# A change to a kernel

A Trainium2 kernel in Tile. Each change is traced through the code before it is run; then its result is given, and at the end why.

## The inputs

From the reference program:

~~~python
D_MODEL = 1024
BATCH = 1
SEQ = 256
DEPTH = 2
HEAD_DIM = 64
ROPE_THETA = 10000.0
NORM_EPS = 1e-6
NEG_INF = -1e30
D_FF = 4 * D_MODEL
Q_BLOCK = 128
MAX_POS_OFFSET = 4096
MLA_HEADS = 8
MLA_Q_RANK = 384
MLA_KV_RANK = 256
MLA_NOPE = 64
MLA_ROPE = 32
MLA_V = 64
DIL_CONFIGS = ((128, 1), (512, 4), (2048, 16))
DIL_GROUPS = len(DIL_CONFIGS)
DIL_HEADS = 4
DIFF_HEADS = 4
DIFF_DIM = 64
MOBA_HEADS = 8
MOBA_BLOCK = 256
MOBA_TOPK = 3
MOBA_Q_CHUNK = 32
N_EVEN = (DEPTH + 1) // 2
N_ODD = DEPTH // 2
EVEN_IN = MLA_Q_RANK + MLA_KV_RANK + MLA_ROPE + 3 * DIL_GROUPS * DIL_HEADS * HEAD_DIM
EVEN_OUT = MLA_HEADS * MLA_V + DIL_HEADS * HEAD_DIM
ODD_IN = 3 * DIFF_HEADS * 2 * DIFF_DIM + 3 * MOBA_HEADS * HEAD_DIM
ODD_OUT = DIFF_HEADS * 2 * DIFF_DIM + MOBA_HEADS * HEAD_DIM
DEPTH_2 = 1
GRID_W = 64
CTX_LEN = 256
MIX_WIDTH = D_MODEL // 2
GQA_HEADS = MIX_WIDTH // HEAD_DIM
GQA_KV_HEADS = GQA_HEADS // 4
NA_HEADS = MIX_WIDTH // HEAD_DIM
NA_WIN_ROWS = 8
N_BRANCHES = 4
def setup_inputs(seed=0):
    out = dict(first_inputs(seed))
    for name, value in second_inputs(seed + 1).items():
        if name != "x":
            out[name + "_2"] = value
    return out
def setup_inputs(seed=0):
    import zlib
    import numpy as np
    out = dict(_drawn_inputs(seed))
    spreads = {}
    factors = {'mla_q_lat_norm': 8.0,
     'mla_kv_lat_norm': 5.971,
     'mla_q_norm': 6.568,
     'mla_k_norm': 5.599,
     'dil_q_norm': 8.0,
     'dil_k_norm': 8.0,
     'diff_q_norm': 4.539,
     'diff_k_norm': 8.0,
     'diff_subln': 3.087,
     'moba_q_norm': 8.0,
     'moba_k_norm': 8.0,
     'norm1_g_2': 8.0,
     'q_norm_g_2': 8.0,
     'k_norm_g_2': 8.0,
     'na_rpb_2': 64.0,
     'conv_b_2': 64.0,
     'conv_norm_g_2': 62.477,
     'final_norm_g_2': 8.284,
     'norm2_g_2': 8.0,
     'router_bias_2': 4.167}
    for name, (base, spread) in spreads.items():
        noise = np.random.default_rng([zlib.crc32(name.encode()), seed]).standard_normal(out[name].shape)
        drawn = base * np.exp(spread * noise) if base else spread * noise
        out[name] = __import__('jax').numpy.asarray(drawn.astype(out[name].dtype))
    for name, factor in factors.items():
        out[name] = (out[name] * factor).astype(out[name].dtype)
    return out
~~~

## The kernel

This version passes the check below. Parts that the changes do not touch are left out, as marked.

~~~python
import math
from contextlib import ExitStack
import numpy as np
import concourse.bass as bass
import concourse.tile as tile
from concourse import mybir
from concourse._compat import with_exitstack
F32 = mybir.dt.float32
F32R = mybir.dt.float32r
I32 = mybir.dt.int32
AF = mybir.ActivationFunctionType
ALU = mybir.AluOpType
AX = mybir.AxisListType
PSUM = bass.MemoryType.PSUM
P = 128
EPS = 1e-6
BIG = 3.0e38
NEG = -1e30
D = 1024
S = 256
NE = 16
EVEN_COLS = [(672 + 384 * i, 1056 + 384 * i) for i in (4, 5, 0, 1, 2, 3)]
ODD_COLS = [(512 * i, 512 * i + 512) for i in range(6)]
FILL = [[6] * 8, [4, 4, 4, 4, 4, 4, 0, 0]]
LAST_T = 4
FORCE = [("A1", "A2"), ("A1", "A2")]
LATE = [4]*6
PACE_DIFF = ()
PACE_MOBA = ()
PACE_MLA = ()
# ... lines 31 to 37 stand in the diff
ROPE_POOL = 1
R_POOL = 0
OTHERS = 4
REST = 2
SHARE = 4
SPLIT_NORM = 1
PRE = ()
XADD = ()
ROOMS = ["hi"] * 5 + ["A5", "ada"]
FIRST_ROOMS = ["A4", "A5", "ada"] + ["hi"] * 5 + ["A2"]
AHEAD = ((0, 0, 0, 0, 1, 1, 1, 1), (1, 1, 1, 1, 1, 1, 1, 1))
EXTRA = [(), ("A4",), ("A4",), (), (), ()]
GATE = [((2,2),(1,1)), ((),()), ((2,2),(1,1)), ((),())]
FILL_FIRST = [3, 3, 0, 0, 0, 1]
FILL_DIL = [0, 2, 3, 0]
POOL_EVEN = ()
PT = 1
# ... lines 55 to 61 stand in the diff
COLS_1024 = [(0, 512), (512, 1024)]
PE_COLS = [(512, (0, 1024)), (256, (512, 1536)), (256, (768, 1792))]
def units(K, cols, inner=1):
    us = [(k0, min(k0 + 512, K), c0, c1) for c0, c1 in cols for k0 in range(0, K, 512)]
    return us if inner else sorted(us)
def even_units():
    return [(k, k + P, 0, 672) for k in range(0, D, P)] + units(D, EVEN_COLS)
def pack(w, us):
    out = []
    for k0, k1, c0, c1 in us:
        b = w[k0:k1, c0:c1].reshape((k1 - k0) // P, P, c1 - c0)
        out.append(b.transpose(1, 0, 2).reshape(-1))
    return np.concatenate(out)
GQ, GK, GV, NQ, NK, NV, FU, CU, GL = 0, 512, 640, 768, 1280, 1792, 2304, 2816, 3840
MERGE = (2, 0, 3, 1)
HALF = list(range(0, 64, 2)) + list(range(1, 64, 2))
IN2_ORDER = (
    [GK + 64 * h + d for h in range(2) for d in HALF] + list(range(GV, GV + 128))
    + [GQ + 64 * h + d for h in range(8) for d in HALF]
    + list(range(CU, CU + 1024)) + list(range(NK, NK + 512)) + list(range(NV, NV + 512))
    + list(range(NQ, NQ + 512)) + list(range(FU, FU + 512))
    + [GL + D * n + c for n in MERGE for c in range(D)]
)
IN2_COLS = [(0, 256)] + [(256 + 512 * i, 768 + 512 * i) for i in range(15)]
GAINS = [("mla_q_lat_norm", 384), ("mla_kv_lat_norm", 256), ("mla_q_norm", 96), ("mla_k_norm", 96),
         ("dil_q_norm", 64), ("dil_k_norm", 64), ("diff_q_norm", 64), ("diff_k_norm", 64),
         ("diff_subln", 128), ("moba_q_norm", 64), ("moba_k_norm", 64), ("diff_lambda", 256),
         ("q_norm_g_2", 64), ("k_norm_g_2", 64), ("router_bias_2", 16)]
GOFF = {}
_o = 0
for _n, _w in GAINS:
    GOFF[_n] = (_o, _w)
    _o += _w
NGAIN = _o
NGAIN1 = GOFF["q_norm_g_2"][0]
def constants():
    q = np.arange(P)[:, None]
    k = np.arange(S)[None, :]
    rel = q + P - k
    ok = [rel >= 0, (rel >= 0) & (rel <= 128), (rel >= 0) & (rel % 4 == 0), (rel >= 0) & (rel % 16 == 0)]
    masks = np.stack([np.where(m, 0.0, NEG) for m in ok], 1)
    t = np.arange(S)
    f = invf()[32:]
    ang = np.concatenate([np.float32(t // 64)[:, None] * f, np.float32(t % 64)[:, None] * f], 1).astype(np.float64)
    ax = np.stack([np.cos(ang), np.sin(ang)], 1).reshape(2, P, 2, 32).transpose(1, 0, 2, 3)
    parts = [
        np.eye(P),
        np.broadcast_to(invf(), (P, 48)),
        (np.arange(P)[:, None] % 32 == 0) & (np.arange(P)[:, None] // 64 == np.arange(2)[None, :]),
        masks.reshape(P, 1024),
        (np.arange(P)[:, None] < np.arange(P)[None, :]) * 1.0,
        np.broadcast_to(np.arange(P), (P, P)),
        ax.reshape(P, 128),
        np.broadcast_to(16.0 - np.arange(16), (P, 16)),
        np.arange(P)[:, None],
        np.arange(P)[:, None] % NE == np.arange(NE)[None, :],
    ]
    return np.concatenate([np.asarray(x, np.float32) for x in parts], 1)
CONST_W = 128 + 1024 + 128 + 128 + 128 + 16 + 1 + 16 + 48 + 2
def invf():
    return np.array(INVF, np.uint32).view(np.float32)
INVF = [
    0x3f800000, 0x3f3ff911, 0x3f0ff59a, 0x3ed7e89b, 0x3ea1e89b, 0x3e72d424, 0x3e361887, 0x3e088d77,
    0x3dcccccd, 0x3d99940e, 0x3d6655c3, 0x3d2cba15, 0x3d0186e2, 0x3cc24350, 0x3c91ad39, 0x3c5a7bf1,
    0x3c23d70a, 0x3bf5b9b0, 0x3bb8449c, 0x3b8a2e77, 0x3b4f3e37, 0x3b1b690d, 0x3ae91528, 0x3aaec98e,
    0x3a83126f, 0x3a44948c, 0x3a136a16, 0x39dd1726, 0x39a5cb5f, 0x3978a814, 0x393a7753, 0x390bd472,
    0x3f800000, 0x3f0ff59a, 0x3ea1e89b, 0x3e361887, 0x3dcccccd, 0x3d6655c3, 0x3d0186e2, 0x3c91ad39,
    0x3c23d70a, 0x3bb8449c, 0x3b4f3e37, 0x3ae91528, 0x3a83126f, 0x3a136a16, 0x39a5cb5f, 0x393a7753,
]
def dft():
    def cs(n):
        a = 2 * np.pi * np.outer(np.arange(n), np.arange(n)) / n
        return np.cos(a) / math.sqrt(n), np.sin(a) / math.sqrt(n)
    cl, sl = cs(S)
    cg, sg = cs(P)
    big = np.concatenate([cl, sl], 1).reshape(2, P, 512).transpose(1, 0, 2).reshape(P, 1024)
    return np.concatenate([big, cg, -sg], 1).astype(np.float32)
def lay_out(i):
    a = {k: np.asarray(v) for k, v in i.items()}
    ft = lambda v: np.ascontiguousarray(v.reshape(-1, P).T)
# ... lines 142 to 194 left out
    def next(self):
        k0, k1, c0, c1 = self.us[self.at]
        n = (k1 - k0) // P * (c1 - c0)
        ap = bass.AP(tensor=self.ap.tensor, offset=self.ap.offset + self.off, ap=[[n, P], [1, n]])
        self.at += 1
        self.off += n * P
        return ap, (k1 - k0) // P, c1 - c0
class Block:
# ... lines 203 to 210 left out
    def slot(self, tag, shape, dt=F32):
        return self.T(shape, tag, 1, dt)
# ... lines 213 to 272 left out
    def proj(self, *args):
        for _ in self.proj_steps(*args):
            pass
# ... lines 276 to 321 left out
    def weave(self, main, side, gemv=(), pace=()):
        gemv, pace = iter(gemv), iter(pace)
        for _ in main:
# ... lines 325 to 327 left out
            if n:
                self.fill(n)
        for _ in side:
            pass
        self.fill(sum(gemv))
# ... lines 333 to 344 left out
    def gemv(self, *args, **kw):
        for _ in self.gemv_steps(*args, **kw):
            pass
    def later(self, *args, **kw):
        self.todo.append(self.gemv_steps(*args, **kw))
    def fill(self, n):
        with self.tc.issue_after(self.last.ins):
            for _ in range(n):
                while self.todo and next(self.todo[0], None) is None:
                    self.todo.pop(0)
    def gemv_steps(self, block, row, mod, js, tiles=(), bias=True, pool=()):
# ... lines 356 to 360 left out
        for j, wt in zip(js, tiles):
            load(j, wt)
        for j in js:
# ... lines 364 to 368 left out
            for r, m in zip(row, mod):
# ... lines 370 to 640 left out
    def first_columns(self):
        nc, A = self.nc, self.A
        V = nc.vector
        tiles = [[[self.slot(s, [P, 2 * D])] for s in ("O0", "O1", "A1", "A0")]]
# ... lines 645 to 647 left out
        xnT = self.slot("A2", [P, 8, S])
# ... lines 649 to 669 left out
        for (w, (c0, _)), ts in zip(PE_COLS, tiles):
# ... lines 671 to 691 left out
    def trig(self, pos, inv):
# ... lines 693 to 696 left out
        tt = iter(range(8))
# ... lines 698 to 767 left out
    def even(self):
# ... lines 769 to 775 left out
        ck = self.slot("A1", [P, 2, 2, S], F32R)
# ... lines 777 to 796 left out
        qT, kT = self.slot("A2", [P, 8, S]), self.slot("A3", [P, 8, S])
# ... lines 798 to 835 left out
        for c in range(2):
# ... lines 837 to 839 left out
            self.fill(FILL_FIRST[c])
        for c in range(2):
            self.proj(su, 384, [(cq[:, 0], cq[:, 1], 0), (cq[:, 0], cq[:, 1], P)], q_evac(c))
            self.fill(FILL_FIRST[2 + c])
        sk = Stream(A["ukv"], units(256, COLS_1024))
        for c in range(2):
            self.proj(sk, 256, [(ck[:, 0], ck[:, 1], 0), (ck[:, 0], ck[:, 1], P)], kv_evac(c))
            self.fill(FILL_FIRST[4 + c])
# ... lines 848 to 851 left out
        dq, dk = self.slot("A0", [P, 6, S]), self.slot("A1", [P, 6, S])
# ... lines 853 to 864 left out
        def dilated():
# ... lines 866 to 885 left out
            last = iter(())
            for h0 in range(0, 4, 2):
                ss = []
                for i in range(2):
                    s = self.slot(("A2", "A3", "H0", "H1")[h0 + i], [P, 2048])[:, :9 * P]
# ... lines 891 to 915 left out
            for _ in last:
                pass
# ... lines 918 to 923 left out
    def causal(self, H, qk, v, scale, oT, k0, rooms=(None, None), tag=lambda: "po"):
# ... lines 925 to 939 left out
        last = iter(())
# ... lines 941 to 955 left out
        for _ in tail:
# ... lines 957 to 981 left out
    def mlp(self, l):
# ... lines 983 to 1004 left out
        for c in range(8):
# ... lines 1006 to 1011 left out
            if c == 0:
                self.out_T(self.first[0], (ah, al), 0, 0)
                pend = (c, ah, al)
                self.fill(FILL[l][c])
# ... lines 1016 to 1037 left out
            self.fill(FILL[l][c])
# ... lines 1039 to 1056 left out
    def odd(self):
# ... lines 1058 to 1080 left out
        q1, v1 = self.slot("A0", [P, 2, 4, S]), self.slot("A1", [P, 2, 512])
        q2, v2 = self.slot("A2", [P, 2, 4, S]), self.slot("A3", [P, 2, 512])
        oT = (self.slot("O0", [P, 8, S], F32R), self.slot("O1", [P, 8, S], F32R))
        def difference():
# ... lines 1085 to 1109 left out
            last = iter(())
# ... lines 1111 to 1142 left out
        for g in (qk_(("diff_q_norm", "diff_k_norm"), q1), val(v1)):
            for _ in g:
                pass
        side = side()
        for _ in difference_whole():
            next(side, None)
        out = self.out_proj(Stream(A["odd_out"], units(D, COLS_1024, 0)), 8, oT)
        for _ in moba:
# ... lines 1151 to 1192 left out
    def mixer(self):
# ... lines 1194 to 1226 left out
        def attend(scores, v, y):
# ... lines 1228 to 1239 left out
            last = iter(())
# ... lines 1241 to 1256 left out
            for _ in last:
                pass
# ... lines 1259 to 1286 left out
        nkT = self.slot("A1", [P, 4, 512])
        zz = self.slot("A2", [P, 2, 4, S])
# ... lines 1289 to 1335 left out
        for _ in range(OTHERS):
            next(side)
        self.flush()
        fills = iter(FILL_GQA)
        for _ in attend(gqa, lambda h, b: gv[:, b, h // 4 * 64:h // 4 * 64 + 64], y0):
            self.fill(next(fills, 0))
            for _ in range(EARLY_CONV if ready else 0):
                next(cv, None)
            next(side, None)
        for _ in side:
            pass
        nv, u = nvs[0], us[0]
        y2, y1 = [self.slot(s, [P, 2, 4, S], F32R) for s in ("A4", "A0")]
        fl = self.load(A["dft"][:, :1024]).rearrange("p (t f) -> p t f", t=2)
        fg = self.load(A["dft"][:, 1024:])
        for g in range(4):
            ps = self.ps()
            for t in range(2):
                nc.tensor.matmul(ps, u[:, t, g * P:g * P + P], fl[:, t], start=t == 0, stop=t == 1)
            a = self.w()
            nc.scalar.copy(a, ps)
            p2 = self.ps()
            nc.tensor.matmul(p2[:, :S], fg[:, :P], a[:, :S], start=True, stop=False)
            nc.tensor.matmul(p2[:, :S], fg[:, P:2 * P], a[:, S:], start=False, stop=True)
            self.split(y2[:, 0, g], y2[:, 1, g], p2[:, :S])
        def normed(y):
            sq = self.T([P, D], "xn")
            sqv = sq.rearrange("p (c t) -> p c t", c=4)
            nc.scalar.activation(sqv, conv, AF.Square)
            ps = self.ps()
            for t in range(2):
                for n in range(4):
                    nc.tensor.matmul(ps[:, t:t + 1], sqv[:, n, t * P:t * P + P], self.ones[:, :1], start=n == 0, stop=n == 3)
            rc = self.T([P, 2], "rc")
            V.tensor_copy(rc, ps[:, :2])
            self.inv_sqrt(rc, rc, 512)
            r = self.ps()[:, :S]
            for t in range(2):
                nc.tensor.transpose(r[:, t * P:t * P + P], rc[:, t:t + 1].to_broadcast([P, P]), self.ident)
            for n in range(4):
                V.scalar_tensor_tensor(conv[:, n], conv[:, n], self.cols[:, 196 + n:197 + n], r, op0=ALU.mult, op1=ALU.mult)
            e = self.T([P, D], "xn")
            ev = e.rearrange("p (c t) -> p c t", c=4)
            nc.scalar.activation(ev, conv, AF.Tanh, scale=0.5)
            V.scalar_tensor_tensor(conv, ev, 1.0, conv, op0=ALU.add, op1=ALU.mult)
            self.split(y[:, 0], y[:, 1], conv, 0.5)
        sb = Stream(A["branch"], units(512, COLS_1024) * 4)
        m = self.slot("O1", [P, 2, D])
        def merge(n, y):
            for j in range(2):
                es = []
                def f(t, ps, w):
                    e = self.T([P, 512], "es")
                    nc.scalar.activation(e, ps, AF.Tanh, scale=0.5)
                    es.append(e)
                yield from self.proj_steps(st, D, acts, f)
                def f(t, ps, w):
                    v = m[:, t, j * 512:j * 512 + 512]
                    if n == 2:
                        V.scalar_tensor_tensor(v, es[t], 1.0, ps, op0=ALU.add, op1=ALU.mult)
                    else:
                        V.scalar_tensor_tensor(es[t], es[t], 1.0, ps, op0=ALU.add, op1=ALU.mult)
                        V.tensor_tensor(v, v, es[t], ALU.add)
                    if n == 1:
                        self.out_T(v, mT, j * 4, t, 0.5)
                self.proj(sb, 512, [(y[:, 0], y[:, 1], 0), (y[:, 0], y[:, 1], P)], f)
                yield
        def merges():
            yield from merge(2, y2)
            yield from merge(0, y0)
            for _ in cv:
                pass
            y3 = self.slot("A4", [P, 2, 4, S], F32R)
            normed(y3)
            yield
            yield from merge(3, y3)
        side = merges()
        fills = iter(FILL_NA)
        for _ in attend(na, lambda h, b: nv[:, b, h * 64:h * 64 + 64], y1):
            for _ in range(CONV):
                next(cv, None)
            self.fill(next(fills, 0))
            next(side, None)
# ... lines 1419 to 1428 stand in the diff
        so = Stream(A["out2"], units(D, COLS_1024))
        ev = self.add_gated(g1, False)
        self.before_route()
        for j in range(2):
            def f(t, ps, w):
                ev(j)(t, ps, w)
                s = slice(j * 512, j * 512 + 512)
                o = self.xT[:, j * 4:j * 4 + 4, t * P:t * P + P]
                self.to_T(o, self.x[t][:, s], 4, self.copied)
                with self.behind(self.last_copy):
                    self.square(t, j)
                V.tensor_tensor(self.h2[:, t, s], self.x[t][:, s], self.ar[:, s], ALU.mult)
                self.logits(t, range(4 * j, 4 * j + 4))
            self.proj(so, D, [(mT[0], mT[1], 0), (mT[0], mT[1], P)], f)
            if j == 0:
                self.sg = Stream(A["gu"], units(D, COLS_1024) * 16)
                self.units0 = [self.expert_unit(self.sg) for _ in range(2)]
    def copied(self, out, in_):
        self.last_copy = self.nc.scalar.copy(out, in_)
    def before_route(self):
        nc = self.nc
        V = nc.vector
        mod = self.mod[2]
        a2 = self.scale_cols(mod, 32, 184)
        self.ar, self.br = [self.row(c, "crow") for c in (a2, mod[:, 24:32])]
        wr = self.load(self.A["router"])[:, :P].rearrange("p (k e) -> p k e", k=8)
        few = self.T([P, D], "row", 2)
        self.wr = few[:, 640:768].rearrange("p (k e) -> p k e", k=8)
        V.tensor_tensor(self.wr, wr, self.bc(a2, [P, 8, NE], 2), ALU.mult)
        self.small = lambda i, n: few[:, 64 * i:64 * i + n]
        self.small2 = lambda i, n: few[:, 64 * i:64 * i + 2 * n].rearrange("p (t e) -> p t e", t=2)
        ps = self.ps()
        for k in range(8):
            nc.tensor.matmul(ps[:NE, :1], wr[:, k], mod[:, 24 + k:25 + k], start=k == 0, stop=k == 7)
        bw, self.rb = self.small(8, 1), self.small(7, NE)
        nc.scalar.copy(bw[:NE], ps[:NE, :1])
        ps = self.ps()
        nc.tensor.matmul(ps[:, :NE], bw[:NE].to_broadcast([NE, P]), self.ident[:NE, :NE], start=True, stop=True)
        nc.scalar.copy(self.rb, ps[:, :NE])
        self.xT = self.slot("H0", [P, 8, S])
        self.h2 = self.slot("A3", [P, 2, D])
        self.lps = None
    def logits(self, t, ks):
        if self.lps is None:
            self.lps = self.ps()
        for k in ks:
            self.nc.tensor.matmul(self.lps[:, t * NE:t * NE + NE], self.xT[:, k, t * P:t * P + P], self.wr[:, k],
                                  start=k == 0 and t == 0, stop=k == 7 and t == 1)
    def route(self, rs):
        nc = self.nc
        V = nc.vector
        ps = self.lps
        c = [0]
        room = self.T([P, 512], "es")
        def t(n=NE):
            c[0] += 2 * n
            return room[:, c[0] - 2 * n:c[0]].rearrange("p (t e) -> p t e", t=2)
        def by4(v):
            return v.rearrange("p t (g e) -> p (t g) e", e=4)
        def flat(v):
            return v.rearrange("p t e -> p (t e)")
        L = t()
        for i in range(2):
            V.scalar_tensor_tensor(L[:, i], ps[:, i * NE:(i + 1) * NE], rs[i], self.rb, op0=ALU.mult, op1=ALU.add)
        self.anchor = [nc.scalar.activation(L, L, AF.Exp, scale=-1.0)]
        yield
        V.tensor_scalar(L, L, 1.0, None, op0=ALU.add)
        sc = t()
        V.reciprocal(sc, L)
        sel = t()
        V.tensor_tensor(sel, sc, self.bc(self.gain("router_bias_2"), [P, 2, NE], 1), ALU.add)
        g4 = by4(sel)
        pair = t(24).rearrange("p t (g e) -> p (t g) e", e=6)
        V.tensor_tensor(pair[:, :, 0:3], g4[:, :, 0:3], g4[:, :, 1:4], ALU.add)
        V.tensor_tensor(pair[:, :, 3:5], g4[:, :, 0:2], g4[:, :, 2:4], ALU.add)
        V.tensor_tensor(pair[:, :, 5:6], g4[:, :, 0:1], g4[:, :, 3:4], ALU.add)
        gs = t(4)
        V.tensor_reduce(flat(gs), pair, axis=AX.X, op=ALU.max)
        def first(v, n):
            mx = t(1)
# ... lines 1509 to 1602 left out
    def experts(self, hh, hl, rk, cnt, gp, rp, own, rest):
# ... lines 1604 to 1730 left out
        for _ in scatter(6):
            pass
        for _ in turn(7):
            pass
# ... lines 1735 to 1745 left out
    def final(self):
        nc = self.nc
        g = self.load(self.A["final_g"].to_broadcast([P, D]))
        xn = self.slot("A2", [P, 2, D])
# ... lines 1750 to 1782 left out
class OutProj:
# ... lines 1784 to 1802 left out
    def finish(self, g, then):
        self.b.begun = then
        for _ in self.steps:
            pass
# ... lines 1807 to 1832 left out
~~~

## The check

Each version is built for the chip and then run in the instruction-level simulator with its race detector on. The run must end, and the outputs must be finite and agree with the reference within bounds. A version can fail by a data race, a semaphore race, a deadlock, NaN or inf, wrong values, a read of memory that it has not written, or a refusal by the build. The simulator fills memory that was never written with NaN and refuses most reads of bytes that still belong to an earlier tile. Tile gives a tile its slot at its first write; tiles of one tag take their slots in the order in which the code first writes them, while other ready work may be reordered; a deadlock over slots is found when the kernel is built.

## Change 1, to the kernel above

~~~diff
--- before.py
+++ after.py
@@ -31,7 +31,7 @@
 PACE_DIL = ()
 RAWS = ["raw"] * 4 + ["xn", "crow", "crow"]
 NRAW = 12
-CONV = 3
+CONV = 2
 TAPS = 3
 EARLY_CONV = 1
 NATIVE = ("raw", "hi", "lo") * 4 + ("hi", "lo")
@@ -55,7 +55,8 @@
 SPLIT_K = 1
 KO = 4
 CONTEXT = [0] * 6 + [2, 2]
-FILL_GQA = [3,2,2,1,2,2,2,1,2,2,2,2,0,2,2,0,4]
+FILL_GQA = [2,2,2,1,2,1,2,1,2,1,2,1,1,1,1,1,1]
+FILL_MERGE = [1, 1, 2, 1, 1, 2]
 FILL_NA = []
 NORM = ((0, 0), (0, 0))
 FILL_EVEN = [4, 2, 1, 2, 0, 0, 3, 2]
@@ -1419,10 +1420,11 @@
         for g in (cv, side):
             for _ in g:
                 pass
+        mT = (self.slot("A1", [P, 8, S], F32R), self.slot("A2", [P, 8, S], F32R))
+        fills = iter(FILL_MERGE)
+        for _ in merge(1, y1):
+            self.fill(next(fills, 0))
         self.fill(99)
-        mT = (self.slot("A1", [P, 8, S], F32R), self.slot("A2", [P, 8, S], F32R))
-        for _ in merge(1, y1):
-            pass
         for i, y in enumerate((y0, y1, y2)):
             self.dump(f"y{i}", y[:, 0].bitcast(F32))
         g1 = self.row(mod[:, 16:24])
~~~

### Trace

1. The hunks, in order.
   - `CONV = 3` becomes 2: steps taken from `cv` per trip of the `attend(na, ...)` loop.
   - `FILL_GQA` gets new values, again 17 entries; `FILL_MERGE = [1, 1, 2, 1, 1, 2]` is new.
   - After the drain of `cv` and `side`, `mT` (tags A1 and A2, [P, 8, S] F32R) is now made before `merge(1, y1)`; the merge loop calls `self.fill(next(fills, 0))` on each yield; `self.fill(99)` moves from before the merge to after it.

2. CONV. `merges()` contains `for _ in cv: pass` before `normed(y3)`, so the convolution is complete before `conv` is squared, whatever number of steps the loop took. The later `for g in (cv, side)` drains what remains. A generator that is exhausted returns at once. Pace alone changes.

3. FILL_GQA sums. Old: 3+2+2+1+2+2+2+1+2+2+2+2+0+2+2+0+4 = 31. New: 2+2+2+1+2+1+2+1+2+1+2+1+1+1+1+1+1 = 24. The sum falls by seven. FILL_MERGE sums to 8. `fill` runs `while self.todo and next(self.todo[0], None) is None: self.todo.pop(0)`, so an empty list is harmless, and `fill(99)` still drains up to 99 afterwards.

4. Does a consumer read a GEMV result before that result exists? The queued jobs produce `mod` columns. The first printed consumer after the merge is `g1 = self.row(mod[:, 16:24])`, which follows `self.fill(99)` in the new text too. `before_route` reads `self.mod[2]` columns 24:32 and, through `scale_cols(mod, 32, 184)`, columns from 32; that is later still. Inside `merge(1, y1)` the printed reads are `y`, `acts`, `st`, `sb`, `m` and `es`, none of them a modulation column. `acts` was already consumed by merges 2, 0 and 3, so its modulation had been available.

5. Trips of the merge loop. The visible yields are those of `yield from self.proj_steps(st, D, acts, f)` and one at the end of each `j`. D = 1024 in 512-row units gives two units per column block; if each unit yields once, there are 2 + 1 per `j`, six altogether, matching six FILL_MERGE entries. The body of `proj_steps` is left out; a different count only shifts fills, since `next(fills, 0)` defaults to 0.

6. `fills` is rebound from `iter(FILL_NA)`. The attention loop that used it is over, and `merge` does not refer to `fills`. The inner `f` closures are bound per `j`.

7. `mT` early: A1 held `nkT`, A2 held `zz`. Is either still read in merge 1? `nkT` serves the neighbourhood attention, which is exhausted before this line. In the old text too, both `slot` calls came before `merge(1, y1)`, and its `self.out_T(v, mT, j * 4, t, 0.5)` is the first write of `mT`. A slot is taken at that first write, not at the call. What changes is that GEMV steps formerly issued before now stand between merge operations.

8. Could those GEMV steps need A1 or A2? `gemv_steps(..., tiles=(), pool=())` loads weights into `wt` taken from given tiles or from slots. If a late job still wrote an A1 or A2 tile after `mT` had taken the slot, its later write would wait for that slot while `mT` is live until `self.proj(so, D, [(mT[0], mT[1], 0), ...])`: a cycle only if that reader depends on the write. The tags of the GEMV tiles decide. `ROOMS = ["hi"] * 5 + ["A5", "ada"]` is the ordinary list; A2 appears in `FIRST_ROOMS`, whose name ties it to the start; `FORCE` names A1 and A2 for two entries. `EXTRA` names A4. The mapping lines are left out, so no printed line places a GEMV write on A1 or A2 at this late point.

9. Could GEMV tiles share tags with merge? Merge projections take streamed weights. A GEMV holding a "hi" tile while the projection asks for one could block only if the GEMV's release stood behind that request. The same interleaving of fills with projection steps occurs in the `gqa` loop's `side` and in `weave`, but the load and release lines are left out, so this remains open.

10. PSUM. GEMV steps and projection steps interleave. If a GEMV kept a bank open across yields, a `self.ps()` could come to wait for it; `attend` and `mlp` have fills among `self.ps()` calls at the same grain. Tile orders the engines on a bank. `lps` is created only in `logits`, after everything is drained.

11. `issue_after(self.last.ins)` adds an edge from each filled instruction to an already issued one, so it points backwards. `self.last` set in the merge projection precedes the filled GEMV; no forward edge arises.

12. Weighing. Values keep their producers ahead of `g1`. The riskiest place is GEMV tiles taking slots between merge 1's writes of `mT`; the closest closing line is `self.fill(99)` ahead of `g1`. A slot deadlock is the remaining danger; the forecast is a pass.

Verdict before the run: it passes the check (chance of passing: 75 in 100).

### Result

The version passed the check. It also gave the right result on a Trainium2 chip.

## Why change 1 passed

A near version read memory that it had not written, or went out of bounds:

~~~text
RuntimeError: Attempt to read data for sbuf tensor A1_1894_9738 (id: 1513) accessed memory that's potentially conflicting with
  - A1_1418_7171 (line 211, id: 1159)
~~~

From that version to this one:

~~~diff
--- before.py
+++ after.py
@@ -57,5 +57,5 @@
 CONTEXT = [0] * 6 + [2, 2]
 FILL_GQA = [2,2,2,1,2,1,2,1,2,1,2,1,1,1,1,1,1]
-FILL_MERGE = [4, 4]
+FILL_MERGE = [1, 1, 2, 1, 1, 2]
 FILL_NA = []
 NORM = ((0, 0), (0, 0))
@@ -1422,6 +1422,7 @@
                 pass
         mT = (self.slot("A1", [P, 8, S], F32R), self.slot("A2", [P, 8, S], F32R))
-        for _, n in zip(merge(1, y1), FILL_MERGE):
-            self.fill(n)
+        fills = iter(FILL_MERGE)
+        for _ in merge(1, y1):
+            self.fill(next(fills, 0))
         self.fill(99)
         for i, y in enumerate((y0, y1, y2)):
~~~

The change was most easily broken by letting the fill list decide how long the merge runs. Here `for _ in merge(1, y1):` runs the generator to its end, and `self.fill(next(fills, 0))` supplies 0 once FILL_MERGE is spent. Every `self.out_T(v, mT, j * 4, t, 0.5)` therefore runs, for both `j` and both `t`, before `self.proj(so, D, [(mT[0], mT[1], 0), (mT[0], mT[1], P)], f)` reads `mT`.

The near version wrote `zip(merge(1, y1), FILL_MERGE)` with `[4, 4]`. By Python's rule, zip pulls a third yield, finds the list spent and drops the generator there. If each `j` yields three times (the body of `proj_steps` is left out; six FILL_MERGE entries suggest it), that point is the end of `j` = 0, so `[:, 4:8]` of the two `mT` tiles is never written.

The message fits: a read of A1_1894_9738, likely `mT[0]`, meets bytes of A1_1418_7171, an earlier A1 tile, likely `nkT`. The deciding rule, that an unwritten part of a tile still belongs to the earlier tile, comes from the check and the message. `self.fill(99)` also stays ahead of `g1`, so the moved GEMV steps are traced before `mod[:, 16:24]` is read.

The trace in hindsight. Step 5 decided it: "a different count only shifts fills, since `next(fills, 0)` defaults to 0" is the line the near version lacked. Step 12 instead ranked slot deadlock as the riskiest place; the near version's failure lay in the generator's length.

Step 1's "now made before `merge(1, y1)`" misleads: `mT` was already made before it, and only moved ahead of `self.fill(99)`; step 7 has this right. Step 11's "each filled instruction" is too wide: `issue_after` adds its edge only from instructions traced on the engine of `self.last.ins`; that the edges point backwards still holds. The sums 31, 24 and 8 recount correctly.

Step 5's two units per block, step 7's use of `nkT` and steps 8 and 9's slot lists rest on left-out lines or names. The pass settles the open slot doubts of steps 8 and 9 for this build, and the chip run gave the right result.

To carry over. When background work is paced by a list beside a generator that writes a tile, check that the generator runs to its end whatever the list's length; a zip with a shorter list drops the remaining writes.
